# A change to a kernel

A Trainium2 kernel in raw Bass. Each change is traced through the code before it is run; then its result is given, and at the end why.

## The inputs

From the reference program:

~~~python
D_MODEL = 1024
BATCH = 1
SEQ = 256
DEPTH = 2
DEC_BATCH = 1
DEC_SEQ = 64
PAST_LEN = 512
CHUNK = 64
N_A_LAYERS = DEPTH // 2
N_B_LAYERS = DEPTH - N_A_LAYERS
N_DENSE = (DEPTH + 1) // 2
N_MOE = DEPTH // 2
GDN_HEADS = 8
GDN_DK = 128
GDN_DV = 128
GDN_QK_W = GDN_HEADS * GDN_DK
GDN_V_W = GDN_HEADS * GDN_DV
GDN_CONV_DIM = 2 * GDN_QK_W + GDN_V_W
GDN_IN_W = GDN_CONV_DIM + GDN_V_W + 2 * GDN_HEADS
CONV_W = 4
FOX_HEADS = 16
FOX_HEAD_DIM = D_MODEL // FOX_HEADS
FOX_W = FOX_HEADS * FOX_HEAD_DIM
KV_PROJ_W = 2 * FOX_W + FOX_HEADS
Q_BLOCK = 128
D_FF = 2816
N_EXPERTS = 8
TOP_K = 2
D_FF_EXPERT = 2816
NORM_EPS = 1e-6
kernel_name = "yoco_gdn_fox_stream_step"
~~~

The reference program's inputs, by name, type and shape:

~~~text
x_prompt: float32 [1, 256, 1024]
x_sample: float32 [1, 64, 1024]
c_prompt: float32 [1, 1024]
c_sample: float32 [1, 1024]
cache_k: float32 [1, 512, 16, 64]
cache_v: float32 [1, 512, 16, 64]
cache_logf: float32 [1, 512, 16]
state_delta: float32 [1, 1, 8, 128, 128]
state_conv: float32 [1, 1, 3, 3072]
ada_w: float32 [2, 1024, 6144]
ada_b: float32 [2, 6144]
pre_mix_g: float32 [2, 1024]
post_mix_g: float32 [2, 1024]
pre_ffn_g: float32 [2, 1024]
post_ffn_g: float32 [2, 1024]
gdn_w_in: float32 [1, 1024, 4112]
gdn_conv_w: float32 [1, 4, 3072]
gdn_a_log: float32 [1, 8]
gdn_dt_bias: float32 [1, 8]
gdn_o_gain: float32 [1, 128]
gdn_w_out: float32 [1, 1024, 1024]
kv_norm_g: float32 [1024]
kv_ada_w: float32 [1024, 2048]
kv_ada_b: float32 [2048]
kv_w: float32 [1024, 2064]
kv_b_f: float32 [16]
fox_w_q: float32 [1, 1024, 1024]
fox_w_o: float32 [1, 1024, 1024]
ffn_w_gate: float32 [1, 1024, 2816]
ffn_w_up: float32 [1, 1024, 2816]
ffn_w_down: float32 [1, 2816, 1024]
moe_router_w: float32 [1, 1024, 8]
moe_router_b: float32 [1, 8]
moe_w_gate: float32 [1, 8, 1024, 2816]
moe_w_up: float32 [1, 8, 1024, 2816]
moe_w_down: float32 [1, 8, 2816, 1024]
~~~

## The kernel

This version passes the check below. Parts that the changes do not touch are left out, as marked.

~~~python
import numpy as np
import concourse.bass as bass
import concourse.mybir as mybir
from concourse.alu_op_type import AluOpType as ALU
from contextlib import ExitStack
F32 = mybir.dt.float32
F32R = mybir.dt.float32r
I32 = mybir.dt.int32
U32 = mybir.dt.uint32
ACT = mybir.ActivationFunctionType
AX = mybir.AxisListType
P = 128
D = 1024
KT = D // P
TP, TS = 256, 64
T = TP + TS
# ... lines 17 to 29 left out
SLAB = 2048
RAW = 6
SPL = 3
# ... lines 33 to 43 left out
        self.sem, self.n = sem, 0
    def take(self, count):
        before = self.n
# ... lines 47 to 50 left out
        self.sem, self.n = sem, 0
# ... lines 52 to 71 left out
UP_SLABS, DOWN_SLABS = 2 * sum(KT * n // SLAB for _, n in CHUNKS), FF // 256
# ... lines 73 to 125 left out
    before = {first["ffn_up"] + AHEAD: ADA_EARLY, first["kv_w"] + AHEAD: ADA_EARLY + 1}
# ... lines 127 to 132 left out
class Kernel:
    def __init__(self, nc, ctx, i, o):
# ... lines 135 to 159 left out
        self.ps = [ctx.enter_context(nc.psum_tensor(f"bank{b}", [P, 512], F32)) for b in range(8)]
# ... lines 161 to 163 left out
        self.split_read = self.sem("split_read")
# ... lines 165 to 170 left out
        self.sig = {n: Signal(self.sem(f"mix_{n}")) for n in ("scaled", "added", "squared", "summed", "part", "logs", "root", "coef",
                                                              "times", "by_act", "by_dve", "hi", "lo", "crossed", "grown", "old", "turned", "copied")}
# ... lines 173 to 182 left out
    def sb(self, name, shape, dt=F32):
        return self.ctx.enter_context(self.nc.sbuf_tensor(name, shape, dt))
    def sem(self, name):
        return self.ctx.enter_context(self.nc.semaphore(name))
    def split_buffers(self, stack, name):
        self.w_hi, self.w_lo = (stack.enter_context(self.nc.sbuf_tensor(f"{part}_{name}", [P, SPL, SLAB], F32R, side="right", align_bytes=128))
                                for part in ("w_hi", "w_lo"))
# ... lines 190 to 201 left out
    def load_next(self, sp):
# ... lines 203 to 210 left out
        else:
            for words, cols, kts, src in self.slabs[n]:
                width = sum(part[1] for part in self.slabs[n])
# ... lines 214 to 218 left out
    def full_at(self, p):
        return 16 * sum(self.parts_at(q) for q in range(p % RAW, p + 1, RAW))
    def full_count(self, n):
        return self.full_at(self.at(n))
    def halves_of(self, n):
        return self.placed.get(n) or (self.w_hi[:, n % SPL, :], self.w_lo[:, n % SPL, :])
    def half_view(self, half, cols, kts):
        return half[:, 0:kts * cols].rearrange("p (k n) -> p k n", k=kts)
    def used(self, n):
        return self.slabs[n][0][2] * sum(part[1] for part in self.slabs[n])
    def split_hi(self, act, n):
        words = self.used(n)
        act.wait_ge(self.raw_full[self.slot(n)], self.full_count(n))
        if n >= SPL:
            act.wait_ge(self.split_read, n - SPL + 1)
        act.activation(self.halves_of(n)[0][:, 0:words], self.raw[:, self.slot(n), 0:words], ACT.Copy).then_inc(self.hi_ready, 1)
    def split_lo(self, dve, n):
# ... lines 236 to 238 left out
        w_hi, w_lo = self.halves_of(n)
        dve.tensor_tensor(w_lo[:, 0:words], self.raw[:, self.slot(n), 0:words], w_hi[:, 0:words], ALU.subtract).then_inc(self.raw_split, 1)
# ... lines 241 to 262 left out
    def ada_banks(self, g):
        return (self.ps[0], self.ps[0]) if g < ADA_EARLY else (self.ps[4], self.ps[7])
# ... lines 265 to 299 left out
    def ada_dve(self, dve, count=1):
        for g, j, n in self.ada_unit("dve", count):
            if j == ADA_GROUP:
                dve.wait_ge(self.ada_turned, g + 1)
                tiles = slice(16 * ADA_ORDER[g], 16 * ADA_ORDER[g] + 16)
# ... lines 305 to 308 left out
    def three(self, pe, out, w_hi, w_lo, x_hi, x_lo, start, stop):
        pe.matmul(out, w_hi, x_hi, start=start, stop=False)
        pe.matmul(out, w_hi, x_lo, start=False, stop=False)
        return pe.matmul(out, w_lo, x_hi, start=False, stop=stop)
# ... lines 313 to 315 left out
    def x_normed(self, kt, s):
        return self.ps[1 + kt // 2][:, kt % 2 * TP:kt % 2 * TP + TP] if s == 0 else self.ps[5][:, kt * TS:(kt + 1) * TS]
# ... lines 318 to 325 left out
def setup_phase(k):
    nc, i = k.nc, k.i
    x_tok = k.y_tok
    with nc.sbuf_tensor("row_squares", [P, D], F32) as row_squares, \
            nc.sbuf_tensor("rows_a", [112, P], F32) as rows_a, \
            nc.sbuf_tensor("rows_b", [89, P], F32) as rows_b, \
            nc.sbuf_tensor("conv_rows", [7, QKV_T * P], F32) as conv_rows, \
            nc.sbuf_tensor("block_masks", [P, 6, P], F32) as masks, \
            nc.sbuf_tensor("x_squares", [P, 3], F32) as ss, nc.sbuf_tensor("x_diag", [P, 3, P], F32) as diag, \
            nc.semaphore("rows_in") as rows_in, nc.semaphore("first_in") as first_in, nc.semaphore("x_root") as root, nc.semaphore("x_diag_ready") as diag_ready, \
            nc.semaphore("small_in") as small_in, nc.semaphore("const_ready") as const_ready, \
            nc.semaphore("turned") as turned, nc.semaphore("copied") as copied, \
            nc.semaphore("c_cleared") as cleared, nc.semaphore("c_ready") as cond_ready, nc.Block() as block:
# ... lines 339 to 414 left out
        def _(pe):
            def turn(n):
# ... lines 417 to 419 left out
                for q, src in enumerate(ins):
                    last = pe.transpose(k.ps[6 + n % 2][:, q * width:(q + 1) * width], src, k.ident[0:src.shape[0], 0:src.shape[0]])
# ... lines 422 to 469 left out
        def _(dve):
# ... lines 471 to 474 left out
            for rs in (slice(0, TS), slice(TS, P)):
# ... lines 476 to 479 left out
            def copy(n):
                ins, width, dst = turns[n]
                dve.wait_ge(turned, n + 1)
                src = k.ps[6 + n % 2][:, 0:len(ins) * width].rearrange("p (q n) -> p q n", n=width)
# ... lines 484 to 490 left out
            last.then_inc(diag_ready, 1)
            for n in range(n_first, len(turns)):
                copy(n)
            dve.wait_ge(const_ready, 2)
            for rs in (slice(0, TS), slice(TS, P)):
                dve.tensor_tensor(k.masks[rs, :, :], masks[rs, :, rs], k.ident[rs, rs].unsqueeze(1).to_broadcast([TS, 6, TS]), ALU.add)
            dve.wait_ge(copied, len(turns))
            k.ahead_lo(dve, 0)
            k.ada_dve(dve, 4)
            k.ada_dve(dve, 1)
class Renewal:
    def __init__(self, k, gain, scale, shift, halves=True, residual=True):
        self.k, self.gain, self.scale, self.shift, self.hi, self.lo = k, gain, scale, shift, None, None
        self.residual, self.rstd = residual, k.rstd
        self.k_coef = k.coef_next if residual else k.coef
        take = {n: s.take for n, s in k.sig.items()}
        self.one_by_one = 1 if halves else 0
        self.n_act = KT if halves else KT - 1
        self.coef0, self.times0 = take["coef"](1), take["times"](KT // 2 + self.one_by_one)
        self.by_act0, self.by_dve0 = take["by_act"](self.n_act), take["by_dve"](KT - self.n_act)
        if halves:
            self.hi0, self.lo0 = take["hi"](KT), take["lo"](KT)
    def into(self, hi, lo):
        self.hi, self.lo = hi, lo
# ... lines 515 to 520 stand in the diff
            pe.wait_ge(sig["by_act"].sem, self.by_act0 + kt + 1)
        else:
            pe.wait_ge(sig["by_dve"].sem, self.by_dve0 + kt - self.n_act + 1)
    def timed(self, kt):
        return self.times0 + (kt + 1 if kt < 2 * self.one_by_one else kt // 2 + 1 + self.one_by_one)
    def scale_act(self, act, kt):
        k, sig = self.k, self.k.sig
        act.wait_ge(sig["times"].sem, self.timed(kt))
        for s, (c0, n) in enumerate(STREAMS):
            last = act.activation(k.yT[:, kt, c0:c0 + n], k.yT[:, kt, c0:c0 + n], ACT.Identity,
                                  scale=self.k_coef[:, kt, s:s + 1], bias=self.shift[:, kt, s:s + 1])
        last.then_inc(sig["by_act"].sem, 1)
    def scale_dve(self, dve, kt):
        k, sig = self.k, self.k.sig
        dve.wait_ge(sig["times"].sem, self.timed(kt))
        for s, (c0, n) in enumerate(STREAMS):
            last = dve.tensor_scalar(k.yT[:, kt, c0:c0 + n], k.yT[:, kt, c0:c0 + n], self.k_coef[:, kt, s:s + 1],
                                     self.shift[:, kt, s:s + 1], ALU.mult, ALU.add)
        last.then_inc(sig["by_dve"].sem, 1)
    def times(self, dve, j):
        k = self.k
        if j < self.one_by_one:
            for kt in (2 * j, 2 * j + 1):
                dve.tensor_tensor(k.yT[:, kt, :], k.xT[:, kt, :], k.rstd, ALU.mult).then_inc(k.sig["times"].sem, 1)
# ... lines 545 to 553 left out
        for kt in range(self.n_act):
# ... lines 555 to 560 left out
        for kt in range(self.n_act, KT):
            self.scale_dve(dve, kt)
    def act(self, act):
        k, sig = self.k, self.k.sig
        act.wait_ge(sig["coef"].sem, self.coef0 + 1)
        def high(kt):
            if self.hi is None:
# ... lines 568 to 572 left out
            act.activation(self.hi[:, kt, :], k.yT[:, kt, :], ACT.Copy).then_inc(sig["hi"].sem, 1)
        self.scale_act(act, 0)
        high(0)
        for kt in range(1, KT):
# ... lines 577 to 581 left out
    def dve(self, dve):
        k, sig = self.k, self.k.sig
        run = k.dve_chain.on(dve)
        def low(kt):
            if self.hi is not None:
                dve.wait_ge(sig["hi"].sem, self.hi0 + kt + 1)
                dve.tensor_tensor(self.lo[:, kt, :], k.yT[:, kt, :], self.hi[:, kt, :], ALU.subtract).then_inc(sig["lo"].sem, 1)
        self.times(dve, 0)
        run(grown_by(k, dve, slice(2, 4)))
        low(0)
        run(add_grown(k, dve, slice(2, 4)))
        self.times(dve, 1)
        run(add_residual(k, dve, run, slice(4, 6)))
        low(1)
        self.times(dve, 2)
        low(2)
        run(add_residual(k, dve, run, slice(6, 8)))
        self.times(dve, 3)
        low(3)
        dve.wait_ge(sig["coef"].sem, self.coef0 + 1)
        for kt in range(self.n_act, KT):
            self.scale_dve(dve, kt)
        for kt in range(4, KT):
            low(kt)
def two(t, j):
    return t[:, 2 * j:2 * j + 2, :]
def grown_by(k, eng, tiles):
    n = tiles.stop - tiles.start
    inv = k.squares[:, 2, :].unsqueeze(1).to_broadcast([P, n, T])
    return eng.tensor_tensor(k.yT[:, tiles, :], k.yT[:, tiles, :], inv, ALU.mult)
def add_grown(k, eng, tiles):
    return eng.tensor_tensor(k.xT[:, tiles, :], k.xT[:, tiles, :], k.yT[:, tiles, :], ALU.add)
def add_residual(k, eng, run, tiles):
    run(grown_by(k, eng, tiles))
    return add_grown(k, eng, tiles)
class Halves:
    def __init__(self, k, src, hi, lo):
        self.k, self.src, self.hi, self.lo = k, src, hi, lo
# ... lines 620 to 625 stand in the diff
    def dve(self, dve):
        for kt in range(KT):
            dve.wait_ge(self.k.sig["hi"].sem, self.hi0 + kt + 1)
            dve.tensor_tensor(self.lo[:, kt, :], self.src[:, kt, :], self.hi[:, kt, :], ALU.subtract).then_inc(self.k.sig["lo"].sem, 1)
def mixed_phase(k, n0, n_slabs, n_k, x_hi, x_lo, gate, gain, sums, renewal, row_out=None, modulation=False):
    nc, sig = k.nc, k.sig
    groups = n_slabs // len(n_k)
    emptied, emptied0 = k.emptied, k.emptied_count
    k.emptied_count += 2 * KT
    take = {n: sig[n].take for n in sig}
    coef0, root0 = take["coef"](1), take["root"](2)
    squared0 = take["squared"](KT)
    summed0, crossed0, grown0, old0 = take["summed"](KT - 2), take["crossed"](KT + 1), take["grown"](KT - 1), take["old"](2 * KT - 1)
    part0 = take["part"](3)
    copied0 = take["copied"](QKV_T // 4) if row_out is not None else 0
    y_sum, r_y = k.squares[:, 2, :], k.squares[:, 2, :]
    sum_bank, cross_bank, grown_bank, old_bank = (k.ps[b][:, 0:T] for b in (7, 6, 2, 3))
    with nc.Block() as block:
        cross_sum, grown_sum, old_sum, cross = (sums[:, n, 0:T] for n in range(4))
        grown = (sums[:, 4, 0:T], sums[:, 5, 0:T])
        @block.sync
        def _(sp):
            if row_out is not None:
# ... lines 649 to 651 left out
            if row_out is not None:
                sp.wait_ge(sig["copied"].sem, copied0 + QKV_T // 4)
                for q in range(QKV_T // 4):
                    for s in range(2):
                        rows = slice(32 * (q % 4) + 3 * s, 32 * (q % 4) + 3 * s + 3)
# ... lines 657 to 659 left out
            if row_out is not None:
                sp.wait_ge(k.stores[0], k.n_store[0])
        @block.tensor
        def _(pe):
            def bank_free(tile):
# ... lines 665 to 673 left out
            def begin_modulation(s, step):
                if modulation and s == n_slabs - 1 and step == n_k[-1] - 1:
                    pe.wait_ge(emptied, emptied0 + 2 * 5)
                    modulate(2)
            def aside(s, step):
                if s == n_slabs - 1 and step == n_k[-1]:
                    old_sums()
                begin_modulation(s, step)
            dense_tiles(k, pe, n0, n_slabs, n_k, x_hi, x_lo, k.ps[0:6], bank_free, half_done=sig["part"].sem, aside=aside)
# ... lines 683 to 693 left out
        def _(act):
            def stats(t):
                bank = k.ps[t % 6]
                if t == KT - 2:
                    act.wait_ge(sig["part"].sem, part0 + 1)
                else:
                    act.wait_ge(k.split_read, n0 + (t // 2 + 1) * len(n_k))
# ... lines 701 to 719 left out
            for s in range(n_slabs):
                if s >= 1 and s % len(n_k) == 0:
                    stats(2 * (s // len(n_k)) - 2)
                    stats(2 * (s // len(n_k)) - 1)
# ... lines 724 to 734 left out
        def _(dve):
# ... lines 736 to 754 left out
            renewal.coefs(dve)
            dve.tensor_tensor(k.coef[:], gate, gain.unsqueeze(2).to_broadcast([P, KT, 2]), ALU.mult).then_inc(sig["coef"].sem, 1)
            for s in range(n_slabs):
                if s >= 1 and s % len(n_k) == 0:
                    sum_up(2 * (s // len(n_k)) - 2)
                    sum_up(2 * (s // len(n_k)) - 1)
                if s < n_slabs - 1 or modulation:
                    k.ahead_lo(dve, n0 + s + AHEAD)
                if s == 0 and row_out is not None:
                    for q in range(QKV_T // 4):
                        rows = slice(32 * (q % 4), 32 * (q % 4) + 6)
                        dve.tensor_copy(row_out[rows, q // 4, :], k.ps[6 + q // 4][rows, :]).then_inc(sig["copied"].sem, 1)
                if s == 0:
                    for kt in range(1, KT):
                        dve.wait_ge(sig["old"].sem, old0 + KT + kt - 1)
                        dve.tensor_tensor(old_sum, old_sum, k.yT[:, kt, :], ALU.add).then_inc(sig["old"].sem, 1)
            sum_up(KT - 2)
            sum_up(KT - 1)
            dve.wait_ge(sig["root"].sem, root0 + 1)
            grown_by(k, dve, slice(0, 2))
            dve.wait_ge(sig["part"].sem, part0 + 3)
            run(dve.tensor_tensor(cross, grown_bank, r_y, ALU.mult))
            run(dve.scalar_tensor_tensor(cross, cross_bank, 2.0, cross, ALU.mult, ALU.add))
            run(dve.tensor_tensor(cross, cross, r_y, ALU.mult))
            run(dve.tensor_tensor(cross, cross, old_bank, ALU.add))
            dve.tensor_scalar(cross, cross, 0.0, None, ALU.max).then_inc(sig["crossed"].sem, 1)
            run(add_grown(k, dve, slice(0, 2)))
def dense_tiles(k, pe, n0, n_slabs, n_k, x_hi, x_lo, banks, bank_free, x_ready=None, aside=None, half_done=None):
    for s in range(n_slabs):
        group, g = divmod(s, len(n_k))
        m = n0 + s
        pe.wait_ge(k.raw_split, m + 1)
        w_hi, w_lo = (k.half_view(half, 256, n_k[g]) for half in k.halves_of(m))
# ... lines 788 to 800 stand in the diff
                last.then_inc(half_done, 1)
            if aside is not None:
                aside(s, n_k[g] * half + q)
        last.then_inc(k.split_read, 1)
def modulated(k, pe):
    def after(s, step):
        if s == 0 and KT <= step < KT + 3:
            k.ada_pe(pe, 1)
        if s == 1 and step == 2 * KT - 1:
            k.ada_pe(pe, 1)
    return after
def conv_phase(k, h32, h_hi, h_lo, qkv, z_silu, last_rows, lnb, g):
    nc, n0, n_slabs = k.nc, k.first["w_in"], 16
    scale, shift = k.mod_tiles(0, SC_M), k.mod_tiles(0, SH_M)
    hi_done, lo_done = k.sig["hi"].sem, k.sig["lo"].sem
    hi0, lo0 = k.sig["hi"].take(KT), k.sig["lo"].take(KT)
    scaled, scaled0 = k.sig["scaled"].sem, k.sig["scaled"].take(KT)
    with nc.sbuf_tensor("xp", [P, 4, T + 6], F32) as xp, nc.sbuf_tensor("conv_acc", [P, 2, T + 3], F32) as acc, \
            nc.semaphore("z_ready") as z_ready, \
            nc.semaphore("xp_ready") as xp_ready, nc.semaphore("xp_ctx") as xp_ctx, nc.semaphore("conv_done") as conv_done, \
            nc.semaphore("conv_step") as conv_step, nc.semaphore("silu_done") as silu_done, \
            nc.semaphore("rows_kept") as rows_kept, nc.sbuf_tensor("gate_a", [P, 2, GC], F32) as ta, \
            nc.semaphore("ba_done") as ba_done, nc.semaphore("a_ready") as a_ready, nc.semaphore("exp_ready") as exp_ready, \
            nc.Block() as block:
        psum = k.ps[7][:, 0:2 * GC].rearrange("p (two j) -> p two j", two=2)
# ... lines 826 to 832 left out
                        sp.dma_start(dst, src).then_inc(k.late_in, 16)
                k.load_through(sp, k.at(n))
        @block.tensor
        def _(pe):
            def bank_free(tile):
                if tile - 6 >= QKV_T:
                    pe.wait_ge(z_ready, tile - 5 - QKV_T)
                elif tile >= 6:
                    pe.wait_ge(xp_ready, tile - 5)
            def gate_products(s, step):
                if not GATES_AT <= s < GATES_AT + 2:
                    return
                n = 2 * KT * (s - GATES_AT) + step
                group, kt = divmod(n, KT)
                if n == 0:
                    pe.wait_ge(k.late_in, 16 * len(k.late))
                if group < 2:
                    c = group
                    last = pe.matmul(psum[:, :, H * c:H * c + H], h32[:, kt, P * c:P * c + P], wba[:, kt, :, :], start=(kt == 0),
                                     stop=(kt == KT - 1))
                else:
                    part = group - 2
                    rows, hs = slice(TS * part, TS * part + TS), slice(4 * part, 4 * part + 4)
                    last = pe.matmul(psum[rows, :, 2 * H:GC], h32[:, kt, TP:T], wba[:, kt, :, hs], start=(kt == 0), stop=(kt == KT - 1))
# ... lines 857 to 863 stand in the diff
        def _(act):
            def silu(t):
                act.wait_ge(conv_done, t + 1)
                act.activation(qkv[:, t, 0:TP], acc[:, t % 2, 0:TP], ACT.Silu)
                act.activation(qkv[:, t, TP:T], acc[:, t % 2, TP + 3:T + 3], ACT.Silu).then_inc(silu_done, 1)
            def finish(s):
                act.wait_ge(k.split_read, n0 + s + 1)
                for t in (2 * s, 2 * s + 1):
                    bank = k.ps[t % 6]
                    if t < QKV_T:
                        if t >= 4:
                            act.wait_ge(conv_done, t - 3)
                            act.wait_ge(rows_kept, t - 3)
                        act.activation(xp[:, t % 4, 3:3 + TP], bank[:, 0:TP], ACT.Copy)
                        act.activation(xp[:, t % 4, TP + 6:T + 6], bank[:, TP:T], ACT.Copy).then_inc(xp_ready, 1)
                    else:
                        act.activation(z_silu[:, t - QKV_T, :], bank[:, 0:T], ACT.Silu).then_inc(z_ready, 1)
            for kt in range(KT):
                act.wait_ge(scaled, scaled0 + kt + 1)
                act.activation(h_hi[:, kt, :], h32[:, kt, :], ACT.Copy).then_inc(hi_done, 1)
                if kt == KT - 2:
                    k.ahead_hi(act, n0 + 1)
            k.ahead_hi(act, n0 + AHEAD - 1)
            for s in range(n_slabs):
# ... lines 888 to 904 left out
        def _(dve):
# ... lines 906 to 919 left out
            for kt in range(KT + 1):
# ... lines 921 to 925 left out
                if kt:
                    dve.wait_ge(hi_done, hi0 + kt)
                    dve.tensor_tensor(h_lo[:, kt - 1, :], h32[:, kt - 1, :], h_hi[:, kt - 1, :], ALU.subtract).then_inc(lo_done, 1)
# ... lines 929 to 955 left out
def unit_phase(k, qkv):
    nc, pieces = k.nc, 2 * H * T // 512
    flat = qkv[:, 0:2 * H, :].rearrange("p t n -> p (t n)")
    sig = k.sig
# ... lines 960 to 963 left out
    with nc.sbuf_tensor("unit_sq", [P, 4, 512], F32) as sq, nc.sbuf_tensor("unit_inv", [P, pieces, 512], F32) as inv, \
# ... lines 965 to 970 left out
        def _(act):
            act.preload_act_table_set(LOG_EXP)
            for j in range(pieces):
                act.wait_ge(summed, summed0 + j + 1)
                act.activation(inv[:, j, :], k.ps[1 + j % 4][:], ACT.Ln, bias=k.eps[:]).then_inc(logs, 1)
# ... lines 976 to 980 left out
        def _(pe):
            for j in range(pieces):
# ... lines 983 to 985 left out
                pe.matmul(k.ps[1 + j % 4][:], k.ones[:], sq[:, j % 4, :], start=True, stop=True).then_inc(summed, 1)
# ... lines 987 to 999 left out
LEVELS = 5
def delta_phase(k, qkv, lnb, g, oT, z_silu, hi, lo, last_rows):
# ... lines 1002 to 1006 left out
    with ExitStack() as mem:
        def sb(name, shape):
            return mem.enter_context(nc.sbuf_tensor(name, shape, F32))
        def sem(name):
            return mem.enter_context(nc.semaphore(name))
# ... lines 1012 to 1035 left out
        sig = k.sig
# ... lines 1037 to 1042 left out
        hi_done, hi_done0 = sig["hi"].sem, sig["hi"].take(5)
        lo_done, lo_done0 = sig["lo"].sem, sig["lo"].take(5)
        n_out = k.first["w_out"]
        block = mem.enter_context(nc.Block())
        b = k.ps
        U = (0, 1, 2)
# ... lines 1049 to 1056 left out
        piece_of = ((slice(0, H), slice(TP, T)), (slice(0, 4), slice(0, P)), (slice(4, 8), slice(0, P)), (slice(0, 4), slice(P, TP)),
                    (slice(4, 8), slice(P, TP)))
# ... lines 1059 to 1063 left out
        cols = (slice(0, P), slice(P, TP), slice(TP, T))
        lower, upper = slice(0, HALF), slice(HALF, P)
        both = (lower, upper)
        steps = [(n, u) for n in range(1, LEVELS + 1) for u in U]
# ... lines 1068 to 1075 left out
        def by64(bank, nh=H):
# ... lines 1077 to 1092 left out
        def _(sp):
# ... lines 1094 to 1099 left out
            sp.wait_ge(xy_ready, len(steps))
# ... lines 1101 to 1106 left out
        def _(pe):
# ... lines 1108 to 1140 left out
            def turn(u, src, banks):
                for h in range(H):
                    if u < S:
                        last = pe.transpose(by128(banks[h // 4])[:, h % 4, :], src[:, h, :], k.ident[:])
                    else:
                        rs, j = part_of(h)
                        last = pe.matmul(by128(banks[0])[rs, j, :], src[:, h, :], k.ident[:], start=True, stop=True)
# ... lines 1148 to 1165 left out
            def product(j):
                n, u = steps[j]
# ... lines 1168 to 1179 left out
            def update(j):
                n, u = steps[j]
# ... lines 1182 to 1201 left out
            def join(c):
                pe.wait_ge(join_ready, c + 1)
                pe.wait_ge(w_ready, len(steps))
# ... lines 1205 to 1208 left out
            def per_head(banks, lhs, rhs):
                for h in range(H):
                    last = pe.matmul(by128(banks[h // 4])[:, h % 4, :], lhs[:, h, :], rhs[:, h, :], start=True, stop=True)
# ... lines 1212 to 1242 left out
            for j in range(len(steps)):
                update(j)
                k.ada_pe(pe, 1)
                if j + 2 < len(steps):
                    product(j + 2)
                elif j == len(steps) - 2:
# ... lines 1249 to 1255 left out
            pe.wait_ge(xy_ready, len(steps))
# ... lines 1257 to 1306 left out
            for q in range(QKV_T // 4):
                part = slice(32 * (q % 4), 32 * (q % 4) + 6)
# ... lines 1309 to 1311 left out
        def _(dve):
# ... lines 1313 to 1334 left out
            def tails(u):
                dve.wait_ge(eg_ready, u + 1)
                if u < S:
                    for half in range(2):
                        hs = slice(4 * half, 4 * half + 4)
# ... lines 1340 to 1346 left out
            def decayed(u):
# ... lines 1348 to 1350 left out
                if u < S:
# ... lines 1352 to 1355 left out
                    for half in range(2):
                        hs = slice(4 * half, 4 * half + 4)
# ... lines 1358 to 1369 left out
            def keys(u):
                dve.wait_ge(k_turned, u + 1)
                dve.wait_ge(tail_ready, u + 1)
                if u < S:
                    for half in range(2):
                        hs = slice(4 * half, 4 * half + 4)
# ... lines 1376 to 1380 left out
            def residue(u, banks):
                for h in range(heads_of[u]):
                    last = dve.scalar_tensor_tensor(v_tok[u][:, h, :], by128(banks[h // 4])[:, h % 4, :], gcol[:, H * u + h:H * u + h + 1],
# ... lines 1384 to 1408 left out
            for j, (n, u) in enumerate(steps):
# ... lines 1410 to 1436 left out
            def low(n):
                dve.wait_ge(hi_done, hi_done0 + n + 1)
                dve.tensor_tensor(piece(lo, n), piece(oT, n), piece(hi, n), ALU.subtract).then_inc(lo_done, 1)
# ... lines 1440 to 1482 left out
        def _(act):
            def exps(u):
# ... lines 1485 to 1488 left out
                e, banks = et_of(u), (b[1], b[2])
# ... lines 1490 to 1496 left out
                if u < S:
                    for half in range(2):
                        last = act.activation(eg[:, 512 * half:512 * half + 512], banks[half][:], ACT.Exp)
# ... lines 1500 to 1512 left out
            def rows_out(u, banks):
                for half in range(heads_of[u] // 4):
                    last = act.activation(v_tok[u][:, 4 * half:4 * half + 4, :], by128(banks[half]), ACT.Copy)
# ... lines 1516 to 1530 left out
            for j, (n, u) in enumerate(steps):
# ... lines 1532 to 1542 left out
                if j == len(steps) - 1:
# ... lines 1544 to 1564 left out
            def high(n):
                act.wait_ge(scaled, scaled0 + n + 1)
                act.activation(piece(hi, n), piece(oT, n), ACT.Copy).then_inc(hi_done, 1)
# ... lines 1568 to 1582 left out
            high(2)
            for n in (3, 4):
                invert(n)
            for n in (3, 4):
                high(n)
def copy_phase(k, n0, n_slabs, n_k, x_hi, x_lo, dst, scale=1.0, renewal=None, rows=None, caches=None, modulation=False):
    nc = k.nc
    groups = n_slabs // len(n_k)
    emptied, emptied0 = k.emptied, k.emptied_count
    k.emptied_count += 2 * groups
    with nc.Block() as block:
        @block.sync
        def _(sp):
            if caches is not None:
                caches.sp(sp)
            if rows is not None:
                rows.far_bias.load(sp, 0, 2, rows.far_bias.first)
                rows.store(sp, "v", rows.v_new)
            k.load_through(sp, k.at(n0 + n_slabs - 1) + RAW)
            if rows is not None:
                rows.sp(sp)
        @block.tensor
        def _(pe):
            def bank_free(tile):
# ... lines 1607 to 1613 stand in the diff
            def finish(group):
                act.wait_ge(k.split_read, n0 + (group + 1) * len(n_k))
                for t in (2 * group, 2 * group + 1):
                    act.activation(dst[:, t, :], k.ps[t % 6][:, 0:T], ACT.Copy, scale=scale).then_inc(emptied, 1)
            if renewal is not None:
                renewal.act(act)
            k.ahead_hi(act, n0 + AHEAD - 1)
            for s in range(n_slabs):
                if s >= 1 and s % len(n_k) == 0:
                    finish(s // len(n_k) - 1)
                k.ahead_hi(act, n0 + s + AHEAD)
                if s == 0 and modulation:
                    k.ada_act(act, ADA_GROUP + 1)
            finish(groups - 1)
        @block.gpsimd
        def _(pool):
            if caches is not None:
                renewal.ready(pool, KT - 1)
                caches.pool(pool)
        @block.vector
        def _(dve):
            if renewal is not None:
                renewal.dve(dve)
            for s in range(n_slabs):
                if rows is not None and s == 1:
                    rows.dve(dve, 2)
                    rows.dve(dve, 3)
                k.ahead_lo(dve, n0 + s + AHEAD)
                if s == 2 and modulation:
                    k.ada_dve(dve, ADA_GROUP + 1)
                if rows is not None and s < 2:
                    rows.dve(dve, 4 * s)
                    rows.dve(dve, 4 * s + 1)
def ffn_up_phase(k, h_hi, h_lo, a_hi, a_lo, renewal):
    nc, n0, n_slabs = k.nc, k.first["ffn_up"], FT
    with nc.sbuf_tensor("gate_silu", [P, 2, T], F32) as gs, \
            nc.semaphore("gate_ready") as gate_ready, nc.semaphore("a_ready") as a_ready, \
            nc.semaphore("a_hi_ready") as hi_ready, nc.semaphore("a_lo_ready") as lo_ready, nc.Block() as block:
        a32 = (k.rstd, k.y_flat[:, KT * T:KT * T + T])
        @block.sync
        def _(sp):
            k.load_through(sp, k.at(n0 + n_slabs - 1) + RAW)
        @block.tensor
        def _(pe):
# ... lines 1658 to 1665 stand in the diff
                act.wait_ge(k.split_read, n0 + f + 1)
                if f >= 2:
                    act.wait_ge(a_ready, f - 1)
                act.activation(gs[:, f % 2, :], k.ps[2 * f % 6][:, 0:T], ACT.Silu).then_inc(gate_ready, 1)
            def high(f):
                act.wait_ge(a_ready, f + 1)
                act.activation(a_hi[:, f, :], a32[f % 2], ACT.Copy).then_inc(hi_ready, 1)
            renewal.act(act)
            k.ahead_hi(act, n0 + AHEAD - 1)
            for s in range(n_slabs):
                if s >= 1:
                    silu(s - 1)
                k.ahead_hi(act, n0 + s + AHEAD)
                if s == 0:
                    k.ada_act(act, ADA_GROUP + 1)
                if s >= 1:
                    high(s - 1)
            silu(n_slabs - 1)
            high(n_slabs - 1)
        @block.vector
        def _(dve):
            def product(f):
                dve.wait_ge(gate_ready, f + 1)
                if f >= 2:
                    dve.wait_ge(lo_ready, f - 1)
                dve.tensor_tensor(a32[f % 2], k.ps[(2 * f + 1) % 6][:, 0:T], gs[:, f % 2, :],
# ... lines 1692 to 1695 left out
            renewal.dve(dve)
# ... lines 1697 to 1707 left out
def value_phase(k, h_hi, h_lo, h32, v_new, logf, past_logf, neg_rows, neg_far, past_k, k_past_t, caches_in, query):
    nc, n0, n_slabs = k.nc, k.first["kv_w2"], 4
    emptied, emptied0 = k.emptied, k.emptied_count
    k.emptied_count += n_slabs
    with nc.sbuf_tensor("lf_t", [P, 3, FH], F32) as lt, \
            nc.semaphore("lf_done") as lf_done, nc.semaphore("lf_pre") as pre, nc.semaphore("lf_ln") as ln_ready, \
            nc.semaphore("lf_ready") as ready, nc.semaphore("sums_done") as sums_done, nc.semaphore("sums_kept") as sums_kept, \
# ... lines 1715 to 1718 left out
        logits = k.ps[6][:, 0:3 * FH].rearrange("p (t h) -> p t h", h=FH)
        own_sums, past_sums = k.ps[6][:, 0:T], k.ps[7]
        prompt_wide = [(wide[:, 4, :], P), (wide[:, 5, :], P)]
        sample_wide = [(wide[:, t, :], P) for t in range(PAST // P)] + [(wide[0:TS, 6, :], TS)]
        def turn_bank(n):
            return k.ps[7 - n % 2]
        @block.sync
        def _(sp):
            k.load_through(sp, k.at(n0 + n_slabs - 1) + RAW)
            sp.wait_ge(ready, 1)
# ... lines 1729 to 1733 left out
        def _(pe):
# ... lines 1735 to 1741 left out
            def sums(n):
                if n == 0:
                    pe.wait_ge(ready, 1)
# ... lines 1745 to 1765 left out
            for s in range(n_slabs):
# ... lines 1767 to 1770 left out
                w_hi = k.slab_view(k.w_hi, m % SPL, 0, 256, KT, 256)
                w_lo = k.slab_view(k.w_lo, m % SPL, 0, 256, KT, 256)
                for t, (t0, nt) in enumerate(TOKEN_TILES):
                    for kt in range(KT):
                        x_hi, x_lo = h_hi[:, kt, t0:t0 + nt], h_lo[:, kt, t0:t0 + nt]
                        last = k.three(pe, k.ps[3 * (s % 2) + t][0:nt, 0:256], x_hi, x_lo, w_hi[:, kt, :], w_lo[:, kt, :],
                                       start=(kt == 0), stop=(kt == KT - 1))
                        if t == 2 and kt == KT - 1:
                            last.then_inc(k.split_read, 1)
# ... lines 1780 to 1790 left out
        def _(act):
            run = k.act_chain.on(act)
            def finish(s):
                act.wait_ge(k.split_read, n0 + s + 1)
                for t, (t0, nt) in enumerate(TOKEN_TILES):
                    last = act.activation(v_new[0:nt, t, s * 256:(s + 1) * 256], k.ps[3 * (s % 2) + t][0:nt, 0:256], ACT.Copy)
# ... lines 1797 to 1811 left out
        def _(dve):
# ... lines 1813 to 1833 left out
            last.then_inc(ready, 1)
# ... lines 1835 to 1846 left out
class FarBias:
# ... lines 1848 to 1853 left out
    def load(self, sp, p0, p1, arrived):
# ... lines 1855 to 1857 left out
        for part, rs in enumerate((slice(0, FD), slice(FD, P))):
            sp.dma_start(self.space[rs, c0:c0 + p1 - p0, :],
                         self.far[part, p0:p1, :].unsqueeze(0).to_broadcast([FD, p1 - p0, PAST])).then_inc(arrived, 16)
    def ready(self, dve, p):
        if p == 0:
            dve.wait_ge(self.first, 80)
        elif p == 2:
            dve.wait_ge(self.rest, 32)
class KeyRows:
# ... lines 1867 to 1870 left out
    def pe(self, pe, n):
        t, half = divmod(n, 2)
# ... lines 1873 to 1875 left out
        for q in range(4):
            last = pe.transpose(self.k.ps[6 + n % 2][0:nt, q * P:(q + 1) * P], self.k_new[:, 4 * half + q, t0:t0 + nt], self.k.ident[:])
        last.then_inc(self.turned, 1)
    def dve(self, dve, n):
        t, half = divmod(n, 2)
        nt = TOKEN_TILES[t][1]
        dve.wait_ge(self.turned, self.turned0 + n + 1)
        dve.tensor_copy(self.k_rows[0:nt, t, half * 512:(half + 1) * 512], self.k.ps[6 + n % 2][0:nt, :]).then_inc(self.copied, 1)
# ... lines 1884 to 1904 left out
def attention_phase(k, qT, k_new, k_past, v_new, v_past, caches_in, neg_rows, far_bias, mask, o_hi, o_lo, slots, cleared_in, n_next):
    nc = k.nc
    with ExitStack() as mem:
        def sb(name, shape):
            return mem.enter_context(nc.sbuf_tensor(name, shape, F32))
        def sem(name):
            return mem.enter_context(nc.semaphore(name))
# ... lines 1912 to 1920 left out
        b = k.ps
        own, past = (b[1], b[2]), b[3]
        rows = (slice(0, FD), slice(FD, P))
# ... lines 1924 to 2007 left out
        def _(dve):
            run = k.dve_chain.on(dve)
            dve.memset(pt[TS:P, :, T_NEW:T_NEW + P], 0.0).then_inc(cleared, 1)
            def shift(p):
# ... lines 2012 to 2026 left out
                far_bias.ready(dve, p)
# ... lines 2028 to 2038 left out
            def early_low(piece):
                w_hi, w_lo = k.halves_of(n_next)
                dve.wait_ge((early_high, k.hi_ready)[piece], (1, n_next + 1)[piece])
                c = slice(SLAB // 2 * piece, SLAB // 2 * (piece + 1))
                return dve.tensor_tensor(w_lo[:, c], k.raw[:, k.slot(n_next), c], w_hi[:, c], ALU.subtract)
# ... lines 2044 to 2060 left out
        def _(act):
# ... lines 2062 to 2070 left out
            def early_piece(piece):
                c = slice(SLAB // 2 * piece, SLAB // 2 * (piece + 1))
# ... lines 2073 to 2114 left out
def moe_phase(k, mem, renewal, h32, h_tok, row, w, idx_f, idx, rounds, slots, scattered_in, y_in, final, gates_ready):
    nc, i = k.nc, k.i
    n0 = k.first["moe"]
    def sb(name, shape, dt=F32):
        return mem.enter_context(nc.sbuf_tensor(name, shape, dt))
# ... lines 2120 to 2128 left out
    with ExitStack() as sems:
        def sem(name):
            return sems.enter_context(nc.semaphore(name))
# ... lines 2132 to 2152 left out
        l_rows = k.ps[6][0:NE, 0:T]
        lp = k.ps[7][:, 4 * NE:7 * NE].rearrange("p (t e) -> p t e", e=NE)
        counts = k.ps[5][0:1, 0:NE]
        rp = k.ps[7][:, 0:4 * NE].rearrange("p (t e) -> p t e", e=NE)
        both = ((slice(0, 2), P), (slice(2, 3), TS))
# ... lines 2158 to 2161 left out
        G, TB, DB, Y = k.ps[0:2], k.ps[2:4], k.ps[4:6], k.ps[6:8]
# ... lines 2163 to 2179 left out
        def _(pool):
# ... lines 2181 to 2203 left out
            def run_round(r):
# ... lines 2205 to 2213 left out
                for e in range(NE):
# ... lines 2215 to 2219 left out
                    if e == LAST and first_round(r):
                        pool.wait_ge(out_sent[0], sent(r, NE))
                        pool.wait_ge(out_sent[1], sent(r, LAST))
                        pool.wait_ge(k.split_read, n0 + LAST * EXPERT_SLABS + BRING_AT)
# ... lines 2224 to 2263 left out
        def _(pe):
            def turn_tile(src, kt):
                half, q = divmod(kt, 4)
                for t, (t0, nt) in enumerate(TOKEN_TILES):
                    last = pe.transpose(k.ps[2 * t + half][0:nt, q * P:(q + 1) * P], src[:, kt, t0:t0 + nt], k.ident[:])
                    if q == 3:
                        last.then_inc(tok_turned, 1)
            for kt in range(KT):
                renewal.scaled(pe, kt)
# ... lines 2273 to 2282 left out
            def turn_rows(src, n):
                t, half = divmod(n, 2)
                t0, nt = TOKEN_TILES[t]
                for q in range(4):
                    last = pe.transpose(k.ps[n][0:nt, q * P:(q + 1) * P], src[:, 4 * half + q, t0:t0 + nt], k.ident[:])
# ... lines 2288 to 2304 left out
            for half in range(2):
                if half:
                    pe.wait_ge(rows_ready, 1)
                for q in range(4):
                    c = slice((4 * half + q) * P, (4 * half + q + 1) * P)
# ... lines 2310 to 2336 left out
            def run_round(r):
                def slab(e, j):
# ... lines 2339 to 2341 left out
                    return (k.slab_view(w, m % SPL, 0, cols, kts, cols) for w in (k.w_hi, k.w_lo))
# ... lines 2343 to 2345 left out
                for e in range(NE):
                    h = slice((e % 2) * P, (e % 2 + 1) * P)
                    pe.wait_ge(hg_hi_done, r * (2 * NE) + (2 * e + 2))
                    pe.wait_ge(hg_lo_done, r * (2 * NE) + (2 * e + 2))
                    for j in range(UP_SLABS):
# ... lines 2351 to 2358 left out
                        w_hi, w_lo = slab(e, j)
                        for q in range(kts):
                            last = k.three(pe, bank[:, 0:n], hg_hi[:, k0 + q, h], hg_lo[:, k0 + q, h], w_hi[:, q, :],
                                           w_lo[:, q, :], start=(k0 + q == 0), stop=(k0 + q == KT - 1))
                        last.then_inc(k.split_read, 1)
                        if j in (5, 9, 13, 17, 21):
                            turn(r, e, j // 4 - 1)
                    for d in range(DOWN_SLABS):
# ... lines 2367 to 2370 left out
                        w_hi, w_lo = slab(e, UP_SLABS + d)
                        for q in range(2):
                            f = 2 * d + q
                            for n in range(2):
                                c = slice(512 * n, 512 * n + 512)
                                last = k.three(pe, DB[n][:], a_hi[:, f, :], a_lo[:, f, :], w_hi[:, q, c], w_lo[:, q, c],
                                               start=(f == 0), stop=(f == FT - 1))
                        last.then_inc(k.split_read, 1)
# ... lines 2379 to 2383 left out
                for t, (t0, nt) in enumerate(TOKEN_TILES):
                    for n in range(2):
                        c = slice(512 * n, 512 * n + 512)
# ... lines 2387 to 2395 left out
        def _(act):
            def high(m):
# ... lines 2398 to 2400 left out
                act.activation(h_tok[0:nt, t, half * 512:(half + 1) * 512], k.ps[KEPT[m]][0:nt, :], ACT.Copy).then_inc(tok_kept, 1)
            def x_row(m):
# ... lines 2403 to 2405 left out
                act.activation(k.x_tok[0:nt, t, half * 512:(half + 1) * 512], k.ps[KEPT[m]][0:nt, :], ACT.Copy).then_inc(tok_kept, 1)
            renewal.act(act)
# ... lines 2408 to 2417 left out
            def split(r, g):
                m = n0 + g
                act.wait_ge(k.raw_full[k.slot(m)], full_count(r, g))
                act.wait_ge(k.split_read, r * ROUND_SLABS + (m - SPL + 1))
                act.activation(k.w_hi[:, m % SPL, :], k.raw[:, k.slot(m), :], ACT.Copy).then_inc(k.hi_ready, 1)
            def silu(r, e, c, j):
                act.wait_ge(k.split_read, r * ROUND_SLABS + (n0 + e * EXPERT_SLABS + j + 1))
# ... lines 2425 to 2437 left out
            def work(r, e, j):
# ... lines 2439 to 2446 left out
                if j == EXPERT_SLABS - 1:
                    act.wait_ge(k.split_read, r * ROUND_SLABS + (n0 + (e + 1) * EXPERT_SLABS))
# ... lines 2449 to 2489 left out
        def _(dve):
            run = k.dve_chain.on(dve)
            renewal.dve(dve)
# ... lines 2493 to 2554 left out
            def split(r, g):
# ... lines 2556 to 2558 left out
                dve.tensor_tensor(k.w_lo[:, m % SPL, :], k.raw[:, k.slot(m), :], k.w_hi[:, m % SPL, :],
                                  ALU.subtract).then_inc(k.raw_split, 1)
            def x_low(r, e, half):
                h = slice(e % 2 * P, (e % 2 + 1) * P)
# ... lines 2563 to 2565 left out
            def keep(r, e):
                dve.wait_ge(k.split_read, r * ROUND_SLABS + (n0 + (e + 1) * EXPERT_SLABS))
# ... lines 2568 to 2570 left out
            def product(r, e, c, j):
                n = CHUNKS[c][1]
                dve.wait_ge(k.split_read, r * ROUND_SLABS + (n0 + e * EXPERT_SLABS + j + 1))
# ... lines 2574 to 2577 left out
            def low(r, e, c):
                n = CHUNKS[c][1]
                q = slice(4 * c, 4 * c + n // P)
# ... lines 2581 to 2633 left out
class Final:
# ... lines 2635 to 2644 left out
    def act(self, act):
# ... lines 2646 to 2657 left out
        for n in range(2):
            last = act.activation(self.junk[0:nt, 2, n * 512:(n + 1) * 512], k.ps[6 + n][0:nt, :], ACT.Square, accum_out=sums[0:nt, 2 + n:3 + n])
# ... lines 2660 to 2663 left out
    def dve(self, dve, gate, banks):
        k, sums, rows = self.k, self.sums, self.rows
        def whole(t):
            for n in range(2):
                c = slice(n * 512, (n + 1) * 512)
                dve.wait_ge(self.told, self.told0 + 2 * t + n + 1)
                last = dve.tensor_tensor(k.y_tok[:, t, c], k.y_tok[:, t, c], banks[t][n][:], ALU.add)
# ... lines 2671 to 2688 left out
        for n in range(2):
            c = slice(n * 512, (n + 1) * 512)
            last = dve.tensor_tensor(rows[0:nt, 2, c], banks[2][n][0:nt, :], gate[0:nt, 1, c], ALU.mult)
# ... lines 2692 to 2699 left out
def build(nc, i, o):
    ctx = ExitStack()
    with ctx:
# ... lines 2703 to 2722 left out
        def parts(stack, name, tiles=KT):
            return tuple(stack.enter_context(nc.sbuf_tensor(f"{name}_{part}", [P, tiles, T], F32R)) for part in ("hi", "lo"))
        with ExitStack() as gdn:
            def sb(name, shape, dt=F32):
                return gdn.enter_context(nc.sbuf_tensor(name, shape, dt))
            with nc.sbuf_tensor("z_silu", [P, H, T], F32) as z_silu:
# ... lines 2729 to 2731 left out
            with nc.sbuf_tensor("qkv", [P, QKV_T, T], F32) as qkv:
# ... lines 2733 to 2736 left out
            with nc.sbuf_tensor("lnb", [P, GC], F32) as lnb, nc.sbuf_tensor("g", [P, GC], F32) as g:
                with ExitStack() as s:
                    h32 = k.yT
                    h_hi, h_lo = parts(s, "h_mix0")
                    conv_phase(k, h32, h_hi, h_lo, qkv, z_silu, last_rows, lnb, g)
# ... lines 2742 to 2757 left out
        with ExitStack() as s:
            a_hi, a_lo = parts(s, "ffn_act", FT)
            with ExitStack() as s2:
                h_hi, h_lo = parts(s2, "h_ffn0")
                ffn_up_phase(k, h_hi, h_lo, a_hi, a_lo, to_ffn.into(h_hi, h_lo))
            k.ada_units([ADA_EARLY + 1])
            to_kv = Renewal(k, k.gain("kv"), k.mod[:, KV_MOD + KT:KV_MOD + 2 * KT, :], k.mod[:, KV_MOD:KV_MOD + KT, :])
            mixed_phase(k, k.first["ffn_down"], 12, [8, 8, 6], a_hi, a_lo, k.mod_tiles(0, GT_F), k.gain("post_ffn", 0),
                        s.enter_context(nc.sbuf_tensor("ffn_sums", [P, 6, T], F32)), to_kv, modulation=True)
        slots = nc.dram_tensor("slot_rows_far", (NE * SLOTS, D), F32).ap()
        with ExitStack() as s:
            def sb(name, shape, dt=F32):
                return s.enter_context(nc.sbuf_tensor(name, shape, dt))
            h_hi, h_lo = parts(s, "h_one")
# ... lines 2772 to 2780 left out
            copy_phase(k, k.first["kv_w"], 4, [KT], h_hi, h_lo, k_new, renewal=to_kv.into(h_hi, h_lo),
                       caches=Caches(k, past_k, past_logf, mask, v_new, caches_in), modulation=True)
            value_phase(k, h_hi, h_lo, k.yT, v_new, logf, past_logf, neg_rows, neg_far, past_k, k_past, caches_in,
                        Renewal(k, k.gain("pre_mix", 1), k.mod_tiles(1, SC_M), k.mod_tiles(1, SH_M), False, False))
            far_bias = FarBias(past_k[:], neg_far, caches_in, cleared_in)
            copy_phase(k, k.first["w_q"], 4, [KT], h_hi, h_lo, k.yT, scale=FD ** -0.5, renewal=Halves(k, k.yT, h_hi, h_lo),
# ... lines 2787 to 2794 left out
            with ExitStack() as s2:
                v_past = s2.enter_context(nc.sbuf_tensor("v_past", [P, PAST // P, D], F32))
                attention_phase(k, k.yT, k_new, k_past, v_new, v_past, caches_in, neg_rows, far_bias, mask, h_hi, h_lo, slots, cleared_in, n_o)
# ... lines 2798 to 2800 left out
            mixed_phase(k, n_o, 4, [KT], h_hi, h_lo, k.mod_tiles(1, GT_M), k.gain("post_mix", 1), k_new[:, 0:6, :], to_router)
        with ExitStack() as s:
            def sb(name, shape, dt=F32):
                return s.enter_context(nc.sbuf_tensor(name, shape, dt))
# ... lines 2805 to 2820 left out
~~~

## The check

Each version is built for the chip and then run in the instruction-level simulator with its race detector on. The run must end, and the outputs must be finite and agree with the reference within bounds. A version can fail by a data race, a semaphore race, a deadlock, NaN or inf, wrong values, a read of memory that it has not written, or a refusal by the build. The simulator fills memory that was never written with NaN and refuses most reads of bytes that still belong to an earlier tile.

## Change 1, to the kernel above

~~~diff
--- before.py
+++ after.py
@@ -515,6 +515,8 @@
         return self
     def ready(self, pe, kt):
         pe.wait_ge(self.k.sig["lo"].sem, self.lo0 + kt + 1)
+    def high_ready(self, pe, kt):
+        pe.wait_ge(self.k.sig["hi"].sem, self.hi0 + kt + 1)
     def scaled(self, pe, kt):
         sig = self.k.sig
         if kt < self.n_act:
@@ -620,6 +622,8 @@
         self.hi0, self.lo0 = k.sig["hi"].take(KT), k.sig["lo"].take(KT)
     def ready(self, pe, kt):
         pe.wait_ge(self.k.sig["lo"].sem, self.lo0 + kt + 1)
+    def high_ready(self, pe, kt):
+        pe.wait_ge(self.k.sig["hi"].sem, self.hi0 + kt + 1)
     def act(self, act):
         for kt in range(KT):
             act.activation(self.hi[:, kt, :], self.src[:, kt, :], ACT.Copy).then_inc(self.k.sig["hi"].sem, 1)
@@ -788,13 +792,24 @@
         if g == 0:
             bank_free(2 * group)
             bank_free(2 * group + 1)
+        if x_ready is not None and s == 0:
+            high_ready, low_ready = x_ready
+            cs = (slice(0, P), slice(P, 2 * P))
+            for kt in range(n_k[0]):
+                high_ready(kt)
+                for half in range(2):
+                    pe.matmul(banks[half][:, 0:T], w_hi[:, kt, cs[half]], x_hi[:, kt, :], start=(kt == 0), stop=False)
+                    pe.matmul(banks[half][:, 0:T], w_lo[:, kt, cs[half]], x_hi[:, kt, :], start=False, stop=False)
+                low_ready(kt)
+                for half in range(2):
+                    last = pe.matmul(banks[half][:, 0:T], w_hi[:, kt, cs[half]], x_lo[:, kt, :], start=False, stop=(kt == sum(n_k) - 1))
+                    if aside is not None:
+                        aside(s, n_k[0] * half + kt)
+            last.then_inc(k.split_read, 1)
+            continue
         steps = [(half, q) for half in range(2) for q in range(n_k[g])]
-        if x_ready is not None and s == 0:
-            steps = [(half, q) for q in range(n_k[g]) for half in range(2)]
         for half, q in steps:
             tile, kt, c = 2 * group + half, sum(n_k[:g]) + q, slice(half * P, (half + 1) * P)
-            if x_ready is not None and s == half == 0:
-                x_ready(kt)
             last = k.three(pe, banks[tile % len(banks)][:, 0:T], w_hi[:, q, c], w_lo[:, q, c], x_hi[:, kt, :],
                            x_lo[:, kt, :], start=(kt == 0), stop=(kt == sum(n_k) - 1))
             if half_done is not None and s == n_slabs - 1 and half == 0 and q == n_k[g] - 1:
@@ -857,7 +872,7 @@
                 if n == 4 * KT - 1:
                     last.then_inc(ba_done, 1)
             dense_tiles(k, pe, n0, n_slabs, [KT], h_hi, h_lo, k.ps[0:6], bank_free,
-                        lambda kt: pe.wait_ge(lo_done, lo0 + kt + 1), aside=gate_products)
+                        (lambda kt: pe.wait_ge(hi_done, hi0 + kt + 1), lambda kt: pe.wait_ge(lo_done, lo0 + kt + 1)), aside=gate_products)
         def read_before(s):
             return (n0) + s
         @block.scalar
@@ -1607,7 +1622,7 @@
                 if tile >= 6:
                     pe.wait_ge(emptied, emptied0 + tile - 5)
             dense_tiles(k, pe, n0, n_slabs, n_k, x_hi, x_lo, k.ps[0:6], bank_free,
-                        None if renewal is None else lambda kt: renewal.ready(pe, kt),
+                        None if renewal is None else (lambda kt: renewal.high_ready(pe, kt), lambda kt: renewal.ready(pe, kt)),
                         aside=modulated(k, pe) if modulation else rows.turns(pe) if rows is not None else None)
         @block.scalar
         def _(act):
@@ -1658,8 +1673,8 @@
             def bank_free(tile):
                 if tile >= 6:
                     pe.wait_ge(a_ready, (tile - 6) // 2 + 1)
-            dense_tiles(k, pe, n0, n_slabs, [KT], h_hi, h_lo, k.ps[0:6], bank_free, lambda kt: renewal.ready(pe, kt),
-                        aside=modulated(k, pe))
+            dense_tiles(k, pe, n0, n_slabs, [KT], h_hi, h_lo, k.ps[0:6], bank_free,
+                        (lambda kt: renewal.high_ready(pe, kt), lambda kt: renewal.ready(pe, kt)), aside=modulated(k, pe))
         @block.scalar
         def _(act):
             def silu(f):
~~~

### Trace

1. The hunks, in order.
- `Renewal.high_ready`: a new PE wait on `mix_hi` at `hi0 + kt + 1`.
- `Halves.high_ready`: the same wait.
- `dense_tiles`: for slab 0 with `x_ready`, a new loop runs per kt. It has a hi wait, then four matmuls (w_hi·x_hi and w_lo·x_hi for `banks[0]` and `banks[1]`), a lo wait, two w_hi·x_lo matmuls with `aside` after each, then `split_read` +1 and `continue`. The old interleaved steps and their single lo wait are removed.
- `conv_phase`: passes a pair of lambdas on `hi_done` and `lo_done`.
- `copy_phase`: passes a pair, or None.
- `ffn_up_phase`: passes a pair.

2. Does the new loop compute the same sums? Each of its callers has `n_k = [KT]`, so `sum(n_k) - 1` is 7. Trip kt=0 uses `start=True` on the first matmul of bank 0 and of bank 1. Trip 3 uses no start and no stop. Trip 7 has `stop=True` on the last w_hi·x_lo. Group 0 gives tile = half, so `banks[half]` is ps[0] or ps[1], as before. The two open groups lie in different banks, so neither `first_mm` clears the other's bits. Each of the three terms appears once per kt and half, 48 matmuls in all. Only the fp32 order changes slightly. The values hold.

3. Are `aside` calls and counts the same? The old code called `aside(s, n_k[g] * half + q)` with steps 0, 8, 1, 9, ..., 7, 15. The new code calls `aside(s, n_k[0] * half + kt)` in the same sequence. `modulated` fires at steps 8, 9 and 10 of s=0, and `GATES_AT` logic sees the same steps. `half_done` is None wherever `x_ready` is given. `last` after kt=7 is the final matmul of bank 1, and TensorE matmuls complete in program order, so `split_read` still rises once, after every read of slab n0. That closes the counts.

4. Is the weight side guarded? `pe.wait_ge(k.raw_split, m + 1)` stands before the new branch, and `w_lo` is made from `w_hi`, so both halves are complete. `bank_free(0)` and `bank_free(1)` are also still called, because g is 0.

5. Can the hi wait hang or be met by other increments? The lo step for kt waits on hi at `hi0 + kt + 1` itself, so PE's old lo wait already implied this level. The printed `mix_hi` increments are all made by ACT, one per kt in order. `Renewal` sets `hi0` when `halves` is true; the printed `halves=False` one goes to `value_phase`, which does not call `dense_tiles`. In `copy_phase`, `Halves` receives the method too. No cycle is added.

6. Is x_hi complete at the early read? In conv, `act.activation(h_hi[:, kt, :], h32[:, kt, :], ACT.Copy).then_inc(hi_done, 1)` writes the whole kt row and increments on completion. `Renewal` and `Halves` do likewise. DVE and PE both only read x_hi afterwards. x_lo is read after `low_ready(kt)`. The operands are ordered.

7. What else did the removed early lo wait cover? In the old code PE wrote ps[0] and ps[1] only once lo(0) was done; now hi(0) suffices. The question is which reads of banks 0 and 1 fell between hi(0) and lo(0).
- In `ffn_up_phase` and `copy_phase`, the printed `Renewal.dve` operations read yT, xT, rstd and `k.squares`, and `scale_act` reads yT; all are SBUF. `Halves` reads `src` in SBUF. Nothing printed there reads bank 0 or 1 in that gap.
- In `conv_phase`, the input comes from elsewhere. `x_normed(kt, s)` returns `self.ps[1 + kt // 2][:, kt % 2 * TP:kt % 2 * TP + TP]` for s=0 and part of ps[5] for s=1. So x_normed(0) and x_normed(1) both live in ps[1], columns 0:256 and 256:512.

8. Is x_normed consumed inside conv? The scaling lines of the conv DVE loop are left out. What is printed points there: conv fetches `scale` and `shift`, takes `scaled` for KT, and ACT waits `scaled0 + kt + 1` per kt before copying `h32[:, kt, :]`. In setup the late work keeps off banks 1 to 5: `ada_banks` gives ps[0] for early groups, and turns use `ps[6 + n % 2]`. The modulation itself is finished only by `k.ada_dve` at setup's end, so scaling by it comes after. h32 row kt is therefore formed from `x_normed(kt, s)` in the loop `for kt in range(KT + 1)`.

9. That loop by hand. Trip 0 scales row 0 (reads ps[1][:, 0:256] and ps[5]); `scaled` is +1. Trip 1 scales row 1 (reads ps[1][:, 256:512]), then `if kt:` waits `hi0 + 1` and writes h_lo[0]; `lo_done` is +1. So old PE, waiting on `lo0 + 1`, came after both reads of ps[1]. Rows 2 to 7 read banks 2 to 4, which slab 1 writes only after lo(7).
New PE: `high_ready(0)` passes at `hi0 + 1`, which needs only row 0 scaled. Then half 1 issues `pe.matmul(banks[1][:, 0:T], ..., start=True)`, writing ps[1] columns 0:320. Row 1's DVE read of columns 256:512 has no wait relating it to that write.

10. Does another line close it? `bank_free(1)` in conv tests `tile - 6 >= QKV_T` and `tile >= 6`; for tile 1 neither holds, so it waits for nothing. `raw_split` at n0+1 concerns slab n0, split by `k.ahead_lo(dve, 0)` in setup. `hi_done` from ACT does not follow row 1. The bytes 256:320 overlap, and TensorE writing a bank while VectorE reads it in the same quadrants is also a PSUM collision. Nothing printed orders the pair.

11. Later trips: kt=1 onward writes ps[1] after lo(0), which follows row 1's read. Only the first trip is open. Bank 0 is no part of x_normed.

12. Weighing: sums, counts, operands and waits in the other phases hold. The conv phase loses an order that the lo wait gave by accident: PE's first write of ps[1] against DVE's read of x_normed(1). Should it slip past a detector, overwritten columns would give wrong values, but the race should be met first. The remaining doubt lies in the unseen scaling lines. The forecast is a data race on PSUM bank 1.

Verdict before the run: it fails with a data race (chance of passing: 9 in 100).

### Result

The version failed with a data race.

~~~text
PsumBankConflict: PSUM bank conflict (core 0): PE WRITE(bank1) and the earlier DVE READ(bank1) both use PSUM bank 1, partitions 0-31, and nothing orders them: the earlier instruction is DVE instruction #27 and engine PE is only synchronized with DVE instructions through #26.
Prior Instruction I-1510 : DVE TensorScalarPtr out=[dt.float32@yT_set+320:[[3072, 128], [1, 256]]] in=[dt.float32@bank1_set+256:[[512, 128], [1, 256]], dt.float32@coef_set+2:[[16, 128], [1, 1]], dt.float32@mod_set+2:[[224, 128], [1, 1]]] op0=AluOpType.mult reverse0=False op1=AluOpType.add reverse1=False apply_transpose=False is_tensor_scalar_addr=False is_scalar_tensor_tensor=False is_tensor_tensor_scan=False negate_second_output=False 
Current Instruction I-393 :  PE Matmult out=[dt.float32@bank1_set:[[512, 128], [1, 320]]] in=[dt.float32r@h_mix0_hi_set:[[2560, 128], [1, 320]], dt.float32r@w_hi_in_set+128:[[6144, 128], [1, 128]]] start_tensor_calc=True stop_tensor_calc=False tile_size=(128, 128) tile_position=(0, 0) 
~~~

## Trying a fix

Step 9 found it: the DVE read at `bank1_set+256` into `yT_set+320` is row 1's scaling, instruction #27, while PE is synchronized only through #26. The repair must put PE's first bank 1 write after that read; conv's `hi0 + 2` does so, since ACT first waits `scaled0 + 2`.

~~~diff
--- before.py
+++ after.py
@@ -873,5 +873,5 @@
                     last.then_inc(ba_done, 1)
             dense_tiles(k, pe, n0, n_slabs, [KT], h_hi, h_lo, k.ps[0:6], bank_free,
-                        (lambda kt: pe.wait_ge(hi_done, hi0 + kt + 1), lambda kt: pe.wait_ge(lo_done, lo0 + kt + 1)), aside=gate_products)
+                        (lambda kt: pe.wait_ge(hi_done, hi0 + max(kt, 1) + 1), lambda kt: pe.wait_ge(lo_done, lo0 + kt + 1)), aside=gate_products)
         def read_before(s):
             return (n0) + s
~~~

At kt=0 PE now waits for `hi0 + 2`, which follows ACT's wait for both scaled rows, so both reads of bank 1 precede its first write. DVE scales row 1 before it waits on `hi0 + 1`, so no cycle arises, and no count changes. The high products still need no low half. The remaining risk is a left-out reader of bank 0 or 1 in another phase that only the old lo wait ordered; the printed lines show none. Chance of passing: 88 in 100.

The patched version passed the check.

The run confirms that `hi0 + 2` orders the named pair; the version was not run on a chip. It cures the fault and keeps the split loop. At kt=0 it gives up the start on row 0 alone, also for bank 0, which needed no more than `hi0 + 1`. `scaled0 + 2` before half 1 would cover the read without ACT's copy of row 1. That DVE scales row 1 before its `hi0 + 1` wait rests on left-out lines.

## Why change 1 failed

The deciding rule is on the Trainium skill's PSUM page: TensorE and VectorE in one bank and quadrant at once raise `PSUM_COLLISION`. A chip would be harmed whenever the two accesses meet; not run. Before the change `x_ready(0)` held PE until `lo0 + 1`. DVE raises that count under `if kt:` in trip 1, evidently after scaling row 1; those scaling lines are left out.

The trace in hindsight. The forecast was right, and by the real cause. Step 9 decided it.

Step 9 is false in "banks 2 to 4, which slab 1 writes": slab 1 holds tiles 2 and 3, so banks 2 and 3; bank 4 is tile 4, in slab 2. The order after lo(7) still holds. Step 5 is false in "one per kt in order": `delta_phase` takes 5 `mix_hi` increments, one per `high(n)` piece.

Steps 8 and 9 rested on left-out scaling lines. The message confirms that row 1 is read from bank 1 into yT.

To carry over. When a consumer's first wait is moved to an earlier signal, list every access by another engine to the memory it writes, in PSUM to the same bank and quadrant, that the later signal had covered and the earlier one does not. Include reads for the next row by the engine that raised the later signal.
